# Depthwise-convolution taps 1 to 3 of the mixer moved from the Vector engine to GpSimd, with a scratch tile and its semaphore

A Trainium2 kernel in raw Bass, reviewed for correctness before it was run.

## The reference

~~~python
import math
import jax, jax.numpy as jnp
from jax import lax
import numpy as np
D_MODEL = 1024
BATCH = 1
SEQ = 256
DEPTH = 2
CHUNK = 64
D_MIX = D_MODEL
D_A = 3 * D_MIX // 8
A_BLOCK_DIM = 64
A_BLOCKS = D_A // A_BLOCK_DIM
CONV_WIDTH = 4
RG_C = 8.0
B_HEAD_DIM = 64
D_B = 3 * D_MIX // 8
B_HEADS = D_B // B_HEAD_DIM
Q_BLOCK = 128
D_C = D_MIX - D_A - D_B
C_GROUP = 16
C_GROUPS = D_C // C_GROUP
C_STATE = 64
N_IN = 2 * D_A + 3 * D_B + B_HEADS + D_C
D_FF = 2816
ALPHA = (2 * DEPTH) ** 0.25
BETA = (8 * DEPTH) ** -0.25
LN_EPS = 1e-5
RMS_EPS = 1e-6
kernel_name = "hybrid_rglru_fox_s5_macaron_deepnorm"
def layer_norm(x, g, b):
    xf = x.astype(jnp.float32)
    mu = jnp.mean(xf, axis=-1, keepdims=True)
    var = jnp.mean(jnp.square(xf - mu), axis=-1, keepdims=True)
    return ((xf - mu) * lax.rsqrt(var + LN_EPS) * g + b).astype(x.dtype)
def rms_norm(x, g):
    xf = x.astype(jnp.float32)
    return xf * lax.rsqrt(jnp.mean(xf * xf, axis=-1, keepdims=True) + RMS_EPS) * g
def swiglu(x, w_gate, w_up, w_down):
    return (jax.nn.silu(x @ w_gate) * (x @ w_up)) @ w_down
def causal_depthwise_conv(x, w, b):
    s = x.shape[1]
    xp = jnp.pad(x, ((0, 0), (CONV_WIDTH - 1, 0), (0, 0)))
    out = b
    for k in range(CONV_WIDTH):
        out = out + w[k] * xp[:, k:k + s]
    return out
def linear_scan(a, b):
    def combine(left, right):
        a_l, b_l = left
        a_r, b_r = right
        return a_l * a_r, a_r * b_l + b_r
    return lax.associative_scan(combine, (a, b), axis=1)[1]
def rg_lru(x, w_a, b_a, w_x, b_x, lam):
    bsz, s, _ = x.shape
    xb = x.reshape(bsz, s, A_BLOCKS, A_BLOCK_DIM)
    r = jax.nn.sigmoid(jnp.einsum('bshi,hij->bshj', xb, w_a).reshape(bsz, s, D_A) + b_a)
    i = jax.nn.sigmoid(jnp.einsum('bshi,hij->bshj', xb, w_x).reshape(bsz, s, D_A) + b_x)
    log_a = -RG_C * r * jax.nn.softplus(-lam)
    a = jnp.exp(log_a)
    gated = jnp.sqrt(-jnp.expm1(2.0 * log_a)) * (i * x)
    return linear_scan(a, gated)
def forgetting_attention(q, k, v, log_f):
    s = q.shape[2]
    scale = B_HEAD_DIM ** -0.5
    c = jnp.cumsum(log_f, axis=-1)
    outs = []
    for blk in range(s // Q_BLOCK):
        q0 = blk * Q_BLOCK
        q1 = q0 + Q_BLOCK
        qb = q[:, :, q0:q1]
        kb = k[:, :, :q1]
        vb = v[:, :, :q1]
        logits = jnp.einsum('bhqd,bhkd->bhqk', qb, kb) * scale
        logits = logits + (c[:, :, q0:q1, None] - c[:, :, None, :q1])
        mask = (q0 + jnp.arange(Q_BLOCK))[:, None] >= jnp.arange(q1)[None, :]
        logits = jnp.where(mask, logits, -jnp.inf)
        p = jax.nn.softmax(logits, axis=-1)
        outs.append(jnp.einsum('bhqk,bhkd->bhqd', p, vb))
    return jnp.concatenate(outs, axis=2)
def s5_ssm(u, a_re, a_im, log_dt, b_re, b_im, c_re, c_im, d, w_glu):
    f32 = jnp.float32
    bsz, s, _ = u.shape
    lam = lax.complex(a_re.astype(f32), a_im.astype(f32))
    dt = jnp.exp(log_dt.astype(f32))[:, None]
    a_bar = jnp.exp(lam * dt)
    b_bar = ((a_bar - 1.0) / lam)[:, :, None] * lax.complex(b_re.astype(f32), b_im.astype(f32))
    c_mat = lax.complex(c_re.astype(f32), c_im.astype(f32))
    ug = u.astype(f32).reshape(bsz, s, C_GROUPS, C_GROUP)
    bu = jnp.einsum('bsgc,gpc->bsgp', ug.astype(jnp.complex64), b_bar)
    a_seq = jnp.broadcast_to(a_bar, (1, s, C_GROUPS, C_STATE))
    h = linear_scan(a_seq, bu)
    y = jnp.einsum('bsgp,gcp->bsgc', h, c_mat).real + d.astype(f32).reshape(C_GROUPS, C_GROUP) * ug
    y = jax.nn.gelu(y.reshape(bsz, s, D_C))
    return y * jax.nn.sigmoid(y @ w_glu.astype(f32))
def hybrid_mixer(x, w_in, conv_w, conv_b, rg_w_a, rg_b_a, rg_w_x, rg_b_x, rg_lambda, fox_b_f,
                 s5_a_re, s5_a_im, s5_log_dt, s5_b_re, s5_b_im, s5_c_re, s5_c_im, s5_d, s5_w_glu,
                 mix_norm_g, w_out):
    f32 = jnp.float32
    bsz, s, _ = x.shape
    z = x @ w_in
    cuts = [int(v) for v in np.cumsum([D_A, D_A, D_B, D_B, D_B, B_HEADS])]
    a_x, a_gate, q, k, v, f_logit, c_u = jnp.split(z, cuts, axis=-1)
    xa = causal_depthwise_conv(a_x, conv_w, conv_b).astype(f32)
    out_a = jax.nn.gelu(a_gate.astype(f32)) * rg_lru(xa, rg_w_a, rg_b_a, rg_w_x, rg_b_x, rg_lambda)
    def heads(t):
        return t.astype(f32).reshape(bsz, s, B_HEADS, B_HEAD_DIM).transpose(0, 2, 1, 3)
    log_f = jax.nn.log_sigmoid(f_logit.astype(f32) + fox_b_f).transpose(0, 2, 1)
    out_b = forgetting_attention(heads(q), heads(k), heads(v), log_f)
    out_b = out_b.transpose(0, 2, 1, 3).reshape(bsz, s, D_B)
    out_c = s5_ssm(c_u, s5_a_re, s5_a_im, s5_log_dt, s5_b_re, s5_b_im, s5_c_re, s5_c_im, s5_d, s5_w_glu)
    g_a, g_b, g_c = jnp.split(mix_norm_g, [D_A, D_A + D_B])
    o = jnp.concatenate([rms_norm(out_a, g_a), rms_norm(out_b, g_b), rms_norm(out_c, g_c)], axis=-1)
    return o.astype(x.dtype) @ w_out
def setup_inputs(seed: int = 0) -> dict:
    key = jax.random.key(seed)
    ks = jax.random.split(key, 40)
    L = DEPTH
    f32 = jnp.float32
    def nrm(k, shape, scale):
        return scale * jax.random.normal(k, shape, f32)
    u_a = jax.random.uniform(ks[11], (L, D_A), f32, minval=0.9, maxval=0.999)
    a0 = u_a ** (1.0 / RG_C)
    rg_lambda = jnp.log(a0) - jnp.log1p(-a0)
    s5_a_im = jnp.pi * jnp.arange(C_STATE, dtype=f32)[None, None, :] + nrm(ks[14], (L, C_GROUPS, C_STATE), 0.01)
    s5_log_dt = jax.random.uniform(ks[15], (L, C_GROUPS), f32, minval=math.log(1e-3), maxval=math.log(1e-1))
    return {
        'x': jax.random.normal(ks[0], (BATCH, SEQ, D_MODEL), f32),
        'ffn1_w_gate': nrm(ks[1], (L, D_MODEL, D_FF), D_MODEL ** -0.5),
        'ffn1_w_up': nrm(ks[2], (L, D_MODEL, D_FF), D_MODEL ** -0.5),
        'ffn1_w_down': nrm(ks[3], (L, D_FF, D_MODEL), BETA * D_FF ** -0.5),
        'ln1_g': 1.0 + nrm(ks[4], (L, D_MODEL), 0.02),
        'ln1_b': nrm(ks[5], (L, D_MODEL), 0.02),
        'w_in': nrm(ks[6], (L, D_MODEL, N_IN), D_MODEL ** -0.5),
        'conv_w': nrm(ks[7], (L, CONV_WIDTH, D_A), CONV_WIDTH ** -0.5),
        'conv_b': nrm(ks[8], (L, D_A), 0.02),
        'rg_w_a': nrm(ks[9], (L, A_BLOCKS, A_BLOCK_DIM, A_BLOCK_DIM), A_BLOCK_DIM ** -0.5),
        'rg_b_a': nrm(ks[10], (L, D_A), 0.02),
        'rg_w_x': nrm(ks[12], (L, A_BLOCKS, A_BLOCK_DIM, A_BLOCK_DIM), A_BLOCK_DIM ** -0.5),
        'rg_b_x': nrm(ks[16], (L, D_A), 0.02),
        'rg_lambda': rg_lambda,
        'fox_b_f': 2.0 + nrm(ks[17], (L, B_HEADS), 0.1),
        's5_a_re': -0.5 + nrm(ks[13], (L, C_GROUPS, C_STATE), 0.01),
        's5_a_im': s5_a_im,
        's5_log_dt': s5_log_dt,
        's5_b_re': nrm(ks[18], (L, C_GROUPS, C_STATE, C_GROUP), (2 * C_GROUP) ** -0.5),
        's5_b_im': nrm(ks[19], (L, C_GROUPS, C_STATE, C_GROUP), (2 * C_GROUP) ** -0.5),
        's5_c_re': nrm(ks[20], (L, C_GROUPS, C_GROUP, C_STATE), (2 * C_STATE) ** -0.5),
        's5_c_im': nrm(ks[21], (L, C_GROUPS, C_GROUP, C_STATE), (2 * C_STATE) ** -0.5),
        's5_d': nrm(ks[22], (L, D_C), 1.0),
        's5_w_glu': nrm(ks[23], (L, D_C, D_C), D_C ** -0.5),
        'mix_norm_g': 1.0 + nrm(ks[24], (L, D_MIX), 0.02),
        'w_out': nrm(ks[25], (L, D_MIX, D_MODEL), BETA * D_MIX ** -0.5),
        'ln2_g': 1.0 + nrm(ks[26], (L, D_MODEL), 0.02),
        'ln2_b': nrm(ks[27], (L, D_MODEL), 0.02),
        'ffn2_w_gate': nrm(ks[28], (L, D_MODEL, D_FF), D_MODEL ** -0.5),
        'ffn2_w_up': nrm(ks[29], (L, D_MODEL, D_FF), D_MODEL ** -0.5),
        'ffn2_w_down': nrm(ks[30], (L, D_FF, D_MODEL), BETA * D_FF ** -0.5),
        'ln3_g': 1.0 + nrm(ks[31], (L, D_MODEL), 0.02),
        'ln3_b': nrm(ks[32], (L, D_MODEL), 0.02),
    }
def reference(x, ffn1_w_gate, ffn1_w_up, ffn1_w_down, ln1_g, ln1_b,
              w_in, conv_w, conv_b, rg_w_a, rg_b_a, rg_w_x, rg_b_x, rg_lambda, fox_b_f,
              s5_a_re, s5_a_im, s5_log_dt, s5_b_re, s5_b_im, s5_c_re, s5_c_im, s5_d, s5_w_glu,
              mix_norm_g, w_out, ln2_g, ln2_b,
              ffn2_w_gate, ffn2_w_up, ffn2_w_down, ln3_g, ln3_b):
    for l in range(DEPTH):
        x = layer_norm(ALPHA * x + 0.5 * swiglu(x, ffn1_w_gate[l], ffn1_w_up[l], ffn1_w_down[l]),
                       ln1_g[l], ln1_b[l])
        mix = hybrid_mixer(x, w_in[l], conv_w[l], conv_b[l], rg_w_a[l], rg_b_a[l], rg_w_x[l], rg_b_x[l],
                           rg_lambda[l], fox_b_f[l],
                           s5_a_re[l], s5_a_im[l], s5_log_dt[l], s5_b_re[l], s5_b_im[l],
                           s5_c_re[l], s5_c_im[l], s5_d[l], s5_w_glu[l],
                           mix_norm_g[l], w_out[l])
        x = layer_norm(ALPHA * x + mix, ln2_g[l], ln2_b[l])
        x = layer_norm(ALPHA * x + 0.5 * swiglu(x, ffn2_w_gate[l], ffn2_w_up[l], ffn2_w_down[l]),
                       ln3_g[l], ln3_b[l])
    return x
_drawn_inputs = setup_inputs
def setup_inputs(seed=0):
    import zlib
    import numpy as np
    out = dict(_drawn_inputs(seed))
    spreads = {}
    factors = {'rg_b_a': 8.0,
     'rg_b_x': 8.0,
     'fox_b_f': 34.304,
     's5_a_re': 64.0,
     's5_a_im': 31.384,
     's5_log_dt': 32.416,
     's5_b_re': 44.44,
     's5_b_im': 43.672,
     's5_c_re': 45.376,
     's5_c_im': 45.264,
     'mix_norm_g': 5.567}
    for name, (base, spread) in spreads.items():
        noise = np.random.default_rng([zlib.crc32(name.encode()), seed]).standard_normal(out[name].shape)
        drawn = base * np.exp(spread * noise) if base else spread * noise
        out[name] = __import__('jax').numpy.asarray(drawn.astype(out[name].dtype))
    for name, factor in factors.items():
        out[name] = (out[name] * factor).astype(out[name].dtype)
    return out
~~~

## The kernel before

This version passed the check below.

Parts that the change does not touch are left out, as marked.

~~~python
from contextlib import ExitStack
from collections import namedtuple
import math
import concourse.bass as bass
from concourse import mybir
ALU = mybir.AluOpType
ACT = mybir.ActivationFunctionType
F32 = mybir.dt.float32
F32R = mybir.dt.float32r
I32 = mybir.dt.int32
P = 128
DEPTH, SEQ, DM, DFF = 2, 256, 1024, 2816
KD = DM // P
TT = SEQ // P
DA = DB = 384
DC = 256
HEADS, HD = 6, 64
CGROUP, CSTATE = 16, 64
S5_TILES = (DC // CGROUP) * CSTATE // P
BLK = 4
NBLK = SEQ // BLK
CH = 2 * CGROUP
NIN = 2 * DA + 3 * DB + HEADS + DC
ALPHA = (2 * DEPTH) ** 0.25
LN_EPS, RMS_EPS, RG_C = 1e-5, 1e-6, 8.0
PC = 256
PAIRS = DFF // PC
RING = 5
FFN_N = 3 * PAIRS
MIX_N = 13
LAYER_N = 2 * FFN_N + MIX_N
FFN_BASE = (0, FFN_N + MIX_N)
MIX_BASE = FFN_N
LEAD = 2
QK_PIECE = 5
# ... lines 36 to 47 left out
QCOL = 2 * DA
ZPIECES = [4 * DA, 4 * DA + PC, NIN - DC, 0, PC, None, None, None, 2 * PC]
WOUT_ROWS = [3 * PC, 0, PC, 2 * PC]
VT_W = DB - PC + HEADS
ROW = {}
_at = 0
for _name, _n in (("a_re", 8), ("a_im", 8), ("conv_w", 12), ("conv_b", 3), ("b_a", 3), ("b_x", 3), ("lam", 3),
                  ("mix_g", 8), ("unused", 16), ("log_dt", 8)):
    ROW[_name] = _at
    _at += _n
NPAR = _at
N_PARAM_DMAS = 20
PAR_V_ANGLE = 11
PAR_V_DONE = 47
LN_BANKS = [[(4, 5), (6, 7)], [(4, 5), (0, 1)], [(4, 5), (0, 1)]]
TAB_C = 4
TAB_B = TAB_C + 4 + 9 + 18
TAB_CPOW = TAB_B + 24
TAB_DONE = TAB_CPOW + 1 + 10 + 11 * 6
ACT_TILES = 5
RG_V_OM = 1
MATS = 6
RG_V_GATED = 7
F_V_DONE = 17
S5_V_DONE = 10
XTOK_SCALED = (2, 4, 6)
def trunk(nc, x, w, out):
    ctx = ExitStack()
    with ctx:
        ctx.enter_context(nc.allow_non_contiguous_dma(reason="small parameters"))
        def sb(name, shape, dt=F32):
            return ctx.enter_context(nc.sbuf_tensor(name, shape, dt))
        def shared(plain, rounded, shape):
            with nc.sbuf_tensor(plain, shape, F32) as first:
# ... lines 82 to 89 left out
        xn = sb("xn", [P, TT, DM])
        lngb = sb("lngb", [P, 2, DM])
        act_hi = sb("act_hi", [P, ACT_TILES, SEQ], F32R)
        act_lo = sb("act_lo", [P, ACT_TILES, SEQ], F32R)
# ... lines 94 to 119 left out
        bf = sb("bf", [P, HEADS])
        ax = sb("ax", [P, 3, SEQ + 3])
        qT = sb("qT", [P, 3, SEQ])
        kpad = sb("kpad", [P, HEADS, SEQ])
        mixbuf = sb("mixbuf", [P, 9, SEQ])
        uT = sb("uT", [P, 2, SEQ])
        xa, xa_r = shared("xa", "xa_r", [P, 3, SEQ])
        rgbuf, rgbuf_r = shared("rgbuf", "rgbuf_r", [P, 9, SEQ])
        gin, gin_r = shared("gin", "gin_r", [P, 2, 2 * SEQ])
# ... lines 129 to 149 left out
        cnat = gflat[:, 768:1024].rearrange("p (a b n) -> p a b n", a=2, b=2)
        dgd = xa[:, 2, :].rearrange("p (i n) -> p i n", i=S5_TILES)
        crow = mixbuf[:, 3, :]
        btmp = xa[:, 0:2, :].rearrange("p a (b c) -> p (a b) c", c=CGROUP).rearrange("p (a b) c -> p a b c", a=4)
        ptmp = xn[:, 0, :].rearrange("p (a i n) -> p a i n", a=4, i=S5_TILES)
        ksb = xn[0:CH, 1, :].rearrange("p (i n) -> p i n", i=S5_TILES)
        s5_t = xn[:, :, :].rearrange("p t n -> p (t n)").rearrange("p (a n) -> p a n", a=4)
        prob = [lngb[:, 0, i * 384:(i + 1) * 384] for i in range(2)]
        probT = [lngb[:, 1, i * 384:(i + 1) * 384] for i in range(2)]
        qf = xT_f[:, :, :, :].rearrange("p c a n -> p (c a n)").rearrange("p (h n) -> p h n", h=4)
        def block_moves(engine, i):
# ... lines 161 to 174 left out
                return xa_r[:, 0:2, :], gin_r[:, 0, :].rearrange("p (a n) -> p a n", a=2)
            o = 2 * (q % 2)
            return act_hi[:, o:o + 2, :], act_lo[:, o:o + 2, :]
        def out_tile(tile):
            if tile == ACT_TILES:
                return rgbuf_r[:, 3, :], rgbuf_r[:, 6, :]
            o = tile if tile < ACT_TILES else tile - ACT_TILES - 1
            return act_hi[:, o, :], act_lo[:, o, :]
        squared = (gs, osq, ig)
        banks = ctx.enter_context(nc.psum_tensor("bank", [P, 8, 512], F32))
        bank = [banks[:, i, :] for i in range(8)]
        def sem(name):
            return ctx.enter_context(nc.semaphore(name))
        x_loaded = [sem(f"x_loaded{t}") for t in range(TT)]
        const_pool = sem("const_pool")
        const_vec = sem("const_vec")
        raw_loaded = [sem(f"raw_loaded{s}") for s in range(RING)]
        hi_done = sem("hi_done")
        low_copied = sem("low_copied")
        parts_added = sem("parts_added")
        lo_done = sem("lo_done")
        pieces_used = sem("pieces_used")
        lngb_loaded = sem("lngb_loaded")
        params_loaded = sem("params_loaded")
        x0_transposed = sem("x0_transposed")
        x_in_hi = sem("x_in_hi")
        x_in_lo = sem("x_in_lo")
        c_turned = sem("c_turned")
        cpow_ready = sem("cpow_ready")
        b_turned = sem("b_turned")
        bst_ready = sem("bst_ready")
        k_summed = sem("k_summed")
        k_evac = sem("k_evac")
        k_diag = sem("k_diag")
        kst_ready = sem("kst_ready")
        u4_ready = sem("u4_ready")
        s_summed = sem("s_summed")
        y_summed = sem("y_summed")
        y_gelu = sem("y_gelu")
        half_loaded = sem("half_loaded")
        half_hi = sem("half_hi")
        half_lo = sem("half_lo")
        out_ready = sem("out_ready")
        stored = sem("stored")
        table_loaded = sem("table_loaded")
        dt_spread = sem("dt_spread")
        par_turned = sem("par_turned")
        par_ready = sem("par_ready")
        ys_gelu = sem("ys_gelu")
        glu_ready = sem("glu_ready")
        glu_sig = sem("glu_sig")
        sqrt_done = sem("sqrt_done")
        gate_gelu = sem("gate_gelu")
        c_ready = sem("c_ready")
        q_ones = sem("q_ones")
        f_evac = sem("f_evac")
        oc_done = sem("oc_done")
        decay_tanh = sem("decay_tanh")
        c_evac = sem("c_evac")
        Layer = namedtuple("Layer", (
            "par_v", "par_a", "tab_step", "tok_ready", "hid_turned", "silu_done", "hid_done", "hid_hi", "hid_lo", "y_ready", "ln_v", "mv_ready", "std_ready", "xn_ready",
            "xT_turned", "xT_hi_done", "xT_lo_done", "xtok_step", "z_half", "z_evac",
            "conv_first", "conv_step", "gates_ready", "gate_sig", "decay_done",
            "rg_v", "s5_v", "dgd_ready",
            "f_v", "f_a",             "c_loaded", "s_ready", "l_done", "nmx_done", "p_done", "rrec_done", "pn_done", "pt_ready", "pt_evac",
            "pv_done", "ob_evac", "o_hi", "o_lo", "o_sq", "ss_ready", "gstd_done", "grstd_done", "proj_ready",
            "proj_evac"))
        of_layer = [Layer(*(sem(f"{n}{l}") for n in Layer._fields)) for l in range(DEPTH)]
        def used(L, pos):
            return L * LAYER_N + pos + 1
        def gate_sums_done(L, f, q):
            return 2 * ((PAIRS - 1) * (2 * L + f) + q) - 1
        def up_sums_done(L, f, q):
            return gate_sums_done(L, f, q) + 1
        def silu_count(f, q):
            return f * (PAIRS + 1) + q + 2
        gate_w = [w[f"ffn{f}_w_gate"].rearrange("l (k p) (j n) -> l j p k n", p=P, n=PC) for f in (1, 2)]
# ... lines 252 to 255 left out
        def piece(t, n, k, cols):
            return t[:, slot(n), 0:k * cols].rearrange("p (k n) -> p k n", n=cols)
        def prow(name, n):
            return par[:, ROW[name] + n:ROW[name] + n + 1]
        LN_NAMES = ("ln1", "ln2", "ln3")
        V_EVENTS = (0, 1, 2, 3)
        X_BANKS = (4, 5, 0, 1)
        TOK_BANKS = ((6, 7), (4, 5))
# ... lines 264 to 267 left out
        PROJ_BANKS = ((3, 0, 1, 6), (7, 3, 6, 7), (0, 1, 3, 2))
        def proj_bank(g, q):
            return PROJ_BANKS[g][q]
        PROJ_BEFORE = {(1, 1): (0, 0), (2, 0): (0, 1), (2, 1): (0, 2), (1, 2): (0, 3), (1, 3): (1, 0), (2, 2): (1, 1)}
        PROJ_DONE = {(0, 0): 1, (0, 1): 2, (0, 2): 3, (1, 0): 4, (1, 1): 5, (2, 0): 6, (2, 1): 7, (1, 2): 8, (1, 3): 9,
                     (2, 2): 10}
        PROJ_ADDED = {(0, 0): 1, (0, 1): 2, (0, 2): 3, (0, 3): 4, (1, 0): 5, (1, 1): 6, (2, 0): 7, (2, 1): 8, (1, 2): 9,
# ... lines 275 to 277 left out
        def _(sp):
# ... lines 279 to 288 left out
            def small(L):
                rows = {"a_re": "s5_a_re", "a_im": "s5_a_im", "lam": "rg_lambda", "conv_w": "conv_w",
                        "conv_b": "conv_b", "b_a": "rg_b_a", "b_x": "rg_b_x", "mix_g": "mix_norm_g"}
                todo = [(dtrow[64:72, :], w["s5_log_dt"].rearrange("l (t g) -> l t g", g=2)[L]),
                        (dd[0:CH, :], w["s5_d"].rearrange("l (i p) -> l p i", p=CH)[L])]
                for name, key in rows.items():
                    src = w[key]
                    if name == "conv_w":
                        src = src.rearrange("l k (t n) -> l (k t) n", n=P)
                    elif key in ("s5_a_re", "s5_a_im"):
# ... lines 299 to 313 left out
            def ffn(L, f):
# ... lines 315 to 326 left out
                def down(q):
                    load(base + down_pos(f, q), down_w[f][L, q], 2, DM)
                if L or f:
                    gate(0)
                up(0)
# ... lines 332 to 368 left out
        def _(pool):
# ... lines 370 to 374 left out
            pool.memset(eps[:, 1:2], RMS_EPS).then_inc(const_pool, 1)
            pool.memset(ax[:, :, 0:3], 0.0).then_inc(const_pool, 1)
            pool.memset(parR[:, :], 0.0).then_inc(const_pool, 1)
            pool.memset(wrg[:, :, :, :], 0.0).then_inc(const_pool, 1)
# ... lines 379 to 394 left out
            for L in range(DEPTH):
# ... lines 396 to 398 left out
                def load_gb(n):
                    for h, k in enumerate("gb"):
                        src = w[f"{LN_NAMES[n]}_{k}"][L]
                        src = src.rearrange("(o n) -> o n", o=1).to_broadcast([P, DM])
                        pool.dma_start(lngb[:, h, :], src).then_inc(lngb_loaded, 16)
                def scale_rows(owner, n):
                    for t in range(TT):
# ... lines 406 to 457 left out
                    tab(pool.tensor_tensor(im_out, ptmp[:, 2], ptmp[:, 3], ALU.add if sign > 0 else ALU.subtract))
                for b in range(BLK - 1, 0, -1):
                    old, new = slice(b * CH, (b + 1) * CH), slice((b - 1) * CH, b * CH)
                    times_a(bpow[:, 0, :, old], bpow[:, 1, :, old], bpow[:, 0, :, new], bpow[:, 1, :, new], 1)
                assert tabs[0] == TAB_B, tabs
                pool.wait_ge(cpow_ready, 2 * L + 2)
                for b in range(BLK):
                    times_a(cpow[:, 0, :, b, :], cpow[:, 1, :, b, :], cpow[:, 0, :, b + 1, :], cpow[:, 1, :, b + 1, :], -1)
                assert tabs[0] == TAB_CPOW, tabs
                tab(pool.tensor_scalar(dec[:, :, 1:], spread(25, NBLK - 1), 1.0, 1.0, ALU.mult, ALU.mult), settle=False)
                cw, sw = pq[:, 10, :], pq[:, 11, :]
                def double():
                    nonlocal cw, sw
                    tab(pool.tensor_tensor(wp[:, 2, :], cw, cw, ALU.mult), settle=False)
                    tab(pool.tensor_tensor(wp[:, 3, :], sw, sw, ALU.mult), settle=False)
                    tab(pool.tensor_tensor(wp[:, 4, :], cw, sw, ALU.mult))
                    tab(pool.tensor_tensor(wp[:, 0, :], wp[:, 2, :], wp[:, 3, :], ALU.subtract), settle=False)
                    tab(pool.tensor_tensor(wp[:, 1, :], wp[:, 4, :], wp[:, 4, :], ALU.add))
                    cw, sw = wp[:, 0, :], wp[:, 1, :]
                double()
                double()
                n = 1
                while n < NBLK:
                    cb = cw.rearrange("p (a o) -> p a o", o=1).to_broadcast([P, 8, n])
                    sbr = sw.rearrange("p (a o) -> p a o", o=1).to_broadcast([P, 8, n])
                    t0, t1 = ptmp[:, 0, :, 0:n], ptmp[:, 1, :, 0:n]
                    tab(pool.tensor_tensor(ct[:, :, n:2 * n], ct[:, :, 0:n], cb, ALU.mult), settle=False)
                    tab(pool.tensor_tensor(st[:, :, n:2 * n], st[:, :, 0:n], cb, ALU.mult), settle=False)
                    tab(pool.tensor_tensor(t0, st[:, :, 0:n], sbr, ALU.mult), settle=False)
                    tab(pool.tensor_tensor(t1, ct[:, :, 0:n], sbr, ALU.mult))
                    tab(pool.tensor_tensor(ct[:, :, n:2 * n], ct[:, :, n:2 * n], t0, ALU.subtract), settle=False)
                    tab(pool.tensor_tensor(st[:, :, n:2 * n], st[:, :, n:2 * n], t1, ALU.add))
                    double()
                    n *= 2
                assert tabs[0] == TAB_DONE, tabs
                scale_rows(ly, 0)
                pool.wait_ge(ly.xT_lo_done, 4)
                pool.memset(qf[:, :, :], 1.0).then_inc(q_ones, 1)
                def attn_scale(h):
                    pool.wait_ge(ly.rrec_done, h + 1)
                    pool.tensor_scalar(prob[h % 2][:, 0:P], prob[h % 2][:, 0:P], rrec[:, h, 0:1], 1.0, ALU.mult,
                                       ALU.mult).then_inc(ly.pn_done, 1)
                    pool.tensor_scalar(prob[h % 2][:, P:], prob[h % 2][:, P:], rrec[:, h, 1:2], 1.0, ALU.mult,
                                       ALU.mult).then_inc(ly.pn_done, 1)
                def squares(g, src, n):
                    for t in range(n):
                        if g == 1:
                            pool.wait_ge(ly.rg_v, RG_V_GATED + t)
                        elif g == 2:
                            pool.wait_ge(ly.ob_evac, t + 1)
                        pool.tensor_tensor(squared[g][:, t, :], src(t), src(t), ALU.mult)\
                            .then_inc(ly.o_sq, 1)
                pool.wait_ge(y_gelu, L + 1)
                for i in (2, 3):
                    block_moves(pool, i)
                pool.wait_ge(ys_gelu, 16 * L + 16)
                attn_scale(0)
                attn_scale(1)
                pool.wait_ge(oc_done, 2 * L + 2)
                squares(0, lambda t: uT[:, t, :], 2)
                attn_scale(2)
                attn_scale(3)
                attn_scale(4)
                attn_scale(5)
                squares(1, lambda t: gg[:, t, :], 3)
                squares(2, head_out, 3)
                pool.wait_ge(ly.pv_done, HEADS)
                load_gb(1)
                scale_rows(ly, 1)
                load_gb(2)
        @block.scalar
        def _(act):
            A = nc.scalar
            def split_hi(n, cols=slice(None)):
                act.wait_ge(raw_loaded[slot(n)], loaded(n))
                A.activation(piece(whi, n, 8, PC)[:, :, cols], piece(raw, n, 8, PC)[:, :, cols], ACT.Copy).then_inc(hi_done, 1)
            act.wait_ge(const_pool, 11)
            A.activation(std[:, 0:1], eps[:, 0:1], ACT.Silu).then_inc(table_loaded, 1)
            for e in range(4):
                act.wait_ge(x0_transposed, e + 1)
                A.activation(xT_hi[:, 4 * (e % 2):4 * (e % 2) + 4, (e // 2) * P:(e // 2 + 1) * P],
                             bank[X_BANKS[e]][:, :].rearrange("p (a n) -> p a n", a=4), ACT.Copy).then_inc(x_in_hi, 1)
                if e == 1:
                    act.wait_ge(half_loaded, 16)
                    A.activation(whi[:, 0, 0:4 * PC], raw[:, 0, 0:4 * PC], ACT.Copy).then_inc(half_hi, 1)
            act.wait_ge(raw_loaded[0], 16)
            A.activation(whi[:, 0, 4 * PC:], raw[:, 0, 4 * PC:], ACT.Copy).then_inc(hi_done, 1)
            for L in range(DEPTH):
                ly, prev = of_layer[L], of_layer[L - 1] if L else None
                base = L * LAYER_N
                def ahead(n):
# ... lines 549 to 687 left out
                def evac(e, dst, fn=ACT.Copy, **kw):
                    z_wait(e)
                    A.activation(dst, bank[z_bank(e)][:, 0:SEQ], fn, **kw).then_inc(ly.z_evac, 1)
                def blocks_in():
                    z_wait(5)
# ... lines 693 to 700 left out
                def query_out(e, p):
                    z_wait(e)
                    act.wait_ge(q_ones, L + 1)
                    for h in (2 * p, 2 * p + 1):
                        ins = A.activation(qpad(h)[head_rows(h), :], bank[z_bank(e)][head_rows(h), 0:SEQ], ACT.Copy,
                                           scale=HD ** -0.5)
                    ins.then_inc(ly.z_evac, 1)
                def key_out(e, p):
                    z_wait(e)
                    for h in (2 * p, 2 * p + 1):
                        ins = A.activation(kpad[head_rows(h), h, :], bank[z_bank(e)][head_rows(h), 0:SEQ], ACT.Copy)
                    ins.then_inc(ly.z_evac, 1)
                def values_out(t):
                    z_wait(t)
                    A.activation(vv[:, t, 0:PC], bank[2 * t][:, 0:PC], ACT.Copy).then_inc(ly.z_evac, 1)
                    z_wait(2 + t)
                    A.activation(flog[:, t, :], bank[2 * t + 1][:, DB - PC:VT_W], ACT.Copy).then_inc(f_evac, 1)
                    A.activation(vv[:, t, PC:], bank[2 * t + 1][:, 0:DB - PC], ACT.Copy).then_inc(ly.z_evac, 1)
                def conv_tap(f):
                    act.wait_ge(ly.z_evac, 5 + f)
                    A.activation(xa[:, f, :], ax[:, f, 0:SEQ], ACT.Identity, bias=prow("conv_b", f),
                                 scale=prow("conv_w", f)).then_inc(ly.conv_first, 1)
                def gate_sigmoids(f):
                    act.wait_ge(ly.gates_ready, f + 1)
                    A.activation(av[:, f, :], bank[3][:, 0:SEQ], ACT.Sigmoid, bias=prow("b_a", f)).then_inc(ly.gate_sig, 1)
                    A.activation(ig[:, f, :], bank[3][:, SEQ:], ACT.Sigmoid, bias=prow("b_x", f)).then_inc(ly.gate_sig, 1)
                    act.wait_ge(ly.gate_sig, 2 * f + 1)
                    A.activation(th[:, f, :], av[:, f, :], ACT.Tanh, scale=rg[:, 13, f:f + 1]).then_inc(decay_tanh, 1)
# ... lines 729 to 732 left out
                def out_hi(tile, src):
# ... lines 734 to 739 left out
                    g = {0: 6, 1: 7}.get(tile, tile - 2)
                    A.activation(out_tile(tile)[0], src, ACT.Copy, scale=prow("mix_g", g)).then_inc(ly.o_hi, 1)
                def group_std(g, n):
                    act.wait_ge(ly.ss_ready, g + 1)
# ... lines 744 to 769 left out
                ahead_mix(3)
                evac(6, ax[:, 0, 3:])
                conv_tap(0)
                evac(7, ax[:, 1, 3:])
                conv_tap(1)
                ahead_mix(4)
                evac(8, ax[:, 2, 3:])
                conv_tap(2)
                evac(9, gg[:, 0, :])
# ... lines 779 to 846 left out
        def _(vec):
            V = nc.vector
# ... lines 849 to 870 left out
            for L in range(DEPTH):
# ... lines 872 to 1051 left out
                def layer_norm(n):
# ... lines 1053 to 1066 left out
                    def normalise(t):
# ... lines 1068 to 1070 left out
                        for h in range(2):
                            cols = slice(h * 512, (h + 1) * 512)
                            lnstep(V.scalar_tensor_tensor(xn[:, t, cols], xtok[:, t, cols], mv[:, t, 0:1],
                                                          lngb[:, 0, cols], ALU.subtract, ALU.mult))
                            if h == 0:
                                vec.wait_ge(ly.std_ready, TT * n + t + 1)
                                lnstep(V.reciprocal(rstd[:, t:t + 1], std[:, t:t + 1]))
                            settle()
                            V.scalar_tensor_tensor(xn[:, t, cols], xn[:, t, cols], rstd[:, t:t + 1],
                                                   lngb[:, 1, cols], ALU.mult, ALU.add).then_inc(ly.xn_ready, 1)
                    def finish(t):
                        vec.wait_ge(lngb_loaded, 96 * (L + 1))
                        vec.wait_ge(ly.mv_ready, TT * n + t + 1)
                        for h in range(2):
                            cols = slice(h * 512, (h + 1) * 512)
                            lnstep(V.scalar_tensor_tensor(xn[:, t, cols], xtok[:, t, cols], mv[:, t, 0:1],
                                                          lngb[:, 0, cols], ALU.subtract, ALU.mult))
                        vec.wait_ge(ly.std_ready, TT * n + t + 1)
                        lnstep(V.reciprocal(rstd[:, t:t + 1], std[:, t:t + 1]))
                        settle()
                        for h in range(2):
                            cols = slice(h * 512, (h + 1) * 512)
                            V.scalar_tensor_tensor(xtok[:, t, cols], xn[:, t, cols], rstd[:, t:t + 1],
                                                   lngb[:, 1, cols], ALU.mult, ALU.add).then_inc(out_ready, 1)
                    def statistics(t):
                        settle()
# ... lines 1097 to 1100 left out
                            vec.wait_ge(ly.xT_hi_done, 2 * (TT * n + t) + b + 1)
                            rows = slice(4 * b, 4 * b + 4)
                            V.tensor_tensor(xT_lo[:, rows, tok],
                                            bank[LN_BANKS[n][t][b]].rearrange("p (a n) -> p a n", a=4),
                                            xT_hi[:, rows, tok].bitcast(F32), ALU.subtract)\
                                .then_inc(ly.xT_lo_done if n < 2 else x_in_lo, 1)
                    if n == 0:
                        vec.wait_ge(ly.tab_step, TAB_DONE)
                    if n != 1:
                        vec.wait_ge(ly.xtok_step, XTOK_SCALED[n])
                    residual(0, 0)
                    residual(0, 1)
                    if n == 2 and L == DEPTH - 1:
                        statistics(0)
                        finish(0)
                        residual(1, 0)
                        residual(1, 1)
                        statistics(1)
                        finish(1)
                        return
                    normalise(0)
                    if n == 0:
                        split_lo(base + FFN_N + 1, slice(0, VT_W))
                    elif n == 1:
                        proj_add(1, (2, 3))
                    else:
                        ahead(base + LAYER_N + 1)
                    lower_rows(0)
                    residual(1, 0)
                    residual(1, 1)
                    normalise(1)
                    lower_rows(1)
                if L == 0:
                    split_lo(1)
                ffn(0)
                layer_norm(0)
                def ahead_mix(m):
                    split_lo(base + MIX_BASE + m + LEAD)
                def conv(f):
                    for k in range(1, 4):
                        if k == 1:
                            vec.wait_ge(ly.conv_first, f + 1)
                        else:
                            vec.wait_ge(ly.conv_step, 3 * f + k - 1)
                        V.scalar_tensor_tensor(xa[:, f, :], ax[:, f, k:k + SEQ], prow("conv_w", 3 * k + f),
                                               xa[:, f, :], ALU.mult, ALU.add).then_inc(ly.conv_step, 1)
                s5n = [0]
                def s5step(ins):
                    s5n[0] += 1
                    ins.then_inc(ly.s5_v, 1)
                def s5_done():
                    vec.wait_ge(ly.s5_v, s5n[0])
                cosines = ct[:, :, :].rearrange("p i j -> p (i j)").rearrange("p (o n) -> p o n", o=1)\
                    .to_broadcast([P, 2, 2 * SEQ])
                sines = st[:, :, :].rearrange("p i j -> p (i j)").rearrange("p (o n) -> p o n", o=1)\
                    .to_broadcast([P, 2, 2 * SEQ])
                decay = dec[:, :, :].rearrange("p i j -> p (i j)")
                def s5_turn_back():
                    vec.wait_ge(s_summed, L + 1)
                    vec.wait_ge(ly.tab_step, TAB_DONE)
                    vec.wait_ge(ly.xtok_step, XTOK_SCALED[1])
                    vec.wait_ge(ly.xT_turned, 4)
                    s5step(V.tensor_tensor(s5_t[:, 0:2, :], banks[:, 2:4, :], cosines, ALU.mult))
                    s5step(V.tensor_tensor(s5_t[:, 2:4, :], banks[:, 2:4, :], sines, ALU.mult))
                    s5_done()
                    s5step(V.tensor_tensor(gin[:, 0, :], s5_t[:, 0, :], s5_t[:, 3, :], ALU.add))
                    s5step(V.tensor_tensor(gin[:, 1, :], s5_t[:, 1, :], s5_t[:, 2, :], ALU.subtract))
                def s5_scans():
                    s5_done()
                    for r in range(2):
                        s5step(V.tensor_tensor_scan(s5_t[:, r, :], decay, gin[:, r, :], 0.0, ALU.mult, ALU.add))
                def s5_turn_on():
                    s5_done()
                    s5step(V.tensor_tensor(s5_t[:, 2:4, :], s5_t[:, 0:2, :], cosines, ALU.mult))
                    s5step(V.tensor_tensor(gin[:, :, :], s5_t[:, 0:2, :], sines, ALU.mult))
                    s5_done()
                    s5step(V.tensor_tensor(s5_t[:, 0, :], s5_t[:, 2, :], gin[:, 1, :], ALU.subtract))
                    s5step(V.tensor_tensor(s5_t[:, 1, :], s5_t[:, 3, :], gin[:, 0, :], ALU.add))
                    assert s5n[0] == S5_V_DONE
                rgn = [0]
                def rgstep(ins, wait=True):
                    rgn[0] += 1
                    ins.then_inc(ly.rg_v, 1)
                    if wait:
                        vec.wait_ge(ly.rg_v, rgn[0])
                def rg_mid():
# ... lines 1187 to 1189 left out
                    assert rgn[0] == RG_V_OM
                    vec.wait_ge(ly.conv_step, 9)
                    rgstep(V.tensor_tensor(ig[:, :, :], ig[:, :, :], xa[:, :, :], ALU.mult))
                def rg_end():
                    vec.wait_ge(sqrt_done, L + 1)
                    rgstep(V.tensor_tensor(ig[:, :, :], ig[:, :, :], th[:, :, :], ALU.mult))
                    for f in range(3):
                        rgstep(V.tensor_tensor_scan(xa[:, f, :], av[:, f, :], ig[:, f, :], 0.0, ALU.mult, ALU.add),
                               wait=False)
                def rg_gate(f):
                    vec.wait_ge(ly.rg_v, RG_V_OM + 3 + f)
                    if f:
                        vec.wait_ge(ly.z_evac, 14 + f)
                    else:
                        vec.wait_ge(gate_gelu, L + 1)
                    rgstep(V.tensor_tensor(gg[:, f, :], gg[:, f, :], xa[:, f, :], ALU.mult), wait=False)
                fn_ = [0]
                def fstep(ins):
# ... lines 1208 to 1219 left out
                def forget_series():
                    log1p_series(fstep, fx[:, 5], fx[:, 6], fx[:, 7])
                    fstep(V.tensor_tensor(fx[:, 7], fx[:, 7], fx[:, 3], ALU.add))
                    fstep(V.tensor_scalar(logf[:, :, :], fx[:, 7], -1.0, None, ALU.mult))
                    assert fn_[0] == F_V_DONE, fn_
                def blocks_out():
                    vec.wait_ge(y_gelu, L + 1)
                    for i in (0, 1):
                        block_moves(V, i)
                def attn_logits(h):
                    vec.wait_ge(ly.s_ready, h + 1)
                    if h >= 2:
                        vec.wait_ge(ly.pt_ready, h - 1)
                    S = bank[6 + h % 2]
                    V.tensor_tensor_reduce(prob[h % 2][:, 0:P], S[:, 0:P], mask[:, P:], 1.0, -3e38, ALU.add, ALU.max,
                                           mx[:, h, 0:1]).then_inc(ly.l_done, 1)
                    V.tensor_tensor_reduce(prob[h % 2][:, P:], S[:, P:384], mask[:, :], 1.0, -3e38, ALU.add, ALU.max,
                                           mx[:, h, 1:2]).then_inc(ly.l_done, 1)
                    vec.wait_ge(ly.l_done, 2 * h + 2)
                    V.tensor_scalar(nmx[:, h, :], mx[:, h, :], -1.0, None, ALU.mult).then_inc(ly.nmx_done, 1)
                def attn_recip(h):
                    vec.wait_ge(ly.p_done, 2 * h + 2)
                    V.reciprocal(rrec[:, h, :], rsum[:, h, :]).then_inc(ly.rrec_done, 1)
                def out_lo(tile, src):
                    vec.wait_ge(ly.o_hi, tile + 1)
                    g = {0: 6, 1: 7}.get(tile, tile - 2)
                    hi, lo = out_tile(tile)
                    V.scalar_tensor_tensor(lo, src, prow("mix_g", g), hi.bitcast(F32), ALU.mult, ALU.subtract)\
                        .then_inc(ly.o_lo, 1)
                def group_rstd(g):
                    vec.wait_ge(ly.gstd_done, g + 1)
                    V.reciprocal(grstd[:, g, :], gstd[:, g, :]).then_inc(ly.grstd_done, 1)
                ahead_mix(0)
                ahead_mix(1)
                forget()
                ahead_mix(2)
                forget_log()
                forget_series()
                conv(0)
                ahead_mix(3)
                s5_turn_back()
                s5_scans()
                s5_turn_on()
                conv(1)
                conv(2)
                ahead_mix(4)
                ahead_mix(5)
                attn_logits(0)
                attn_logits(1)
                blocks_out()
                attn_recip(0)
                attn_recip(1)
                ahead_mix(6)
                ahead_mix(7)
                attn_logits(2)
                attn_logits(3)
                vec.wait_ge(glu_sig, L + 1)
                for m in range(2):
                    V.tensor_tensor(uT[:, m, :], gs[:, m, :], gin[:, m, 0:SEQ], ALU.mult).then_inc(oc_done, 1)
                ahead_mix(8)
                attn_recip(2)
                attn_recip(3)
                rg_mid()
                attn_logits(4)
                attn_logits(5)
                out_lo(0, uT[:, 0, :])
                out_lo(1, uT[:, 1, :])
                ahead_mix(9)
                attn_recip(4)
                attn_recip(5)
                rg_end()
                group_rstd(0)
                rg_gate(0)
                rg_gate(1)
                ahead_mix(10)
                rg_gate(2)
                out_lo(2, gg[:, 0, :])
                proj_add(0, (0, 1))
                for t in range(1, 3):
                    out_lo(2 + t, gg[:, t, :])
                proj_add(0, (2, 3))
                ahead_mix(11)
                out_lo(5, head_out(0))
# ... lines 1303 to 1312 left out
        def _(pe):
            T = nc.tensor
# ... lines 1315 to 1327 left out
            for L in range(DEPTH):
# ... lines 1329 to 1444 left out
                def ffn(f):
# ... lines 1446 to 1488 left out
                    ins.then_inc(pieces_used, 1)
                    turned = f == 0 or L < DEPTH - 1
                    down_rows(f, ends[1], 1, 0)
                    if turned:
# ... lines 1493 to 1509 left out
                def z_free(e):
                    if e >= 6:
                        pe.wait_ge(ly.z_evac, {6: 1, 7: 2}.get(e, e - 3))
                def z_event(e, part=range(KD)):
                    n0, h = base + MIX_BASE + e // 2, e % 2
# ... lines 1515 to 1528 left out
                def s5_inputs():
                    pe.wait_ge(u4_ready, 16 * L + 16)
                    pe.wait_ge(ly.z_evac, 4)
                    for i in range(S5_TILES):
                        for r in range(2):
# ... lines 1534 to 1546 left out
                def gates(f):
                    pe.wait_ge(ly.conv_step, 3 * f + 3)
                    if f:
                        pe.wait_ge(ly.gate_sig, 2 * f)
                    else:
                        pe.wait_ge(ly.s5_v, 2)
                    for a in range(2):
                        ins = T.matmul(bank[3][:, a * SEQ:(a + 1) * SEQ], wrg[:, a, f, :], xa[:, f, :], start=True, stop=True)
                    ins.then_inc(ly.gates_ready, 1)
                def forget_sums():
# ... lines 1557 to 1560 left out
                def scores(h):
                    if h == 0:
                        pe.wait_ge(ly.c_loaded, 16 * HEADS)
                    if h % 2 == 0:
                        pe.wait_ge(ly.z_evac, 10 + h)
                    if h >= 2:
                        pe.wait_ge(ly.l_done, 2 * h - 2)
                    S = bank[6 + h % 2]
# ... lines 1569 to 1610 left out
                def proj_free(g, q):
                    if (g, q) == (0, 0):
                        pe.wait_ge(ly.gate_sig, 6)
                    elif g == 0 and q < 3:
                        pe.wait_ge(ly.z_evac, 14 + q)
                    elif (g, q) in ((0, 3), (1, 0)):
                        pe.wait_ge(ly.l_done, 2 * HEADS)
# ... lines 1618 to 1717 left out
def build(nc, shapes, out_shape):
    w = {}
    for name, shape in shapes.items():
        w[name] = nc.dram_tensor(f"in_{name}", shape, F32, kind="ExternalInput").ap()
    out = nc.dram_tensor("out", out_shape, F32, kind="ExternalOutput").ap()
# ... lines 1723 to 1733 left out
~~~

## The change

The last three taps of the causal convolution run as fused multiply-adds on the Vector queue, before and after the S5 scans. The change moves them to GpSimd, which is otherwise waiting for `y_gelu` at that point. Each tap becomes a per-partition scale into a scratch tile, then an add into `xa`. The scratch takes the quarter of the layer-norm gain row that the attention probabilities leave unused, so no SBUF is added.

~~~diff
--- before.py
+++ after.py
@@ -209,8 +209,9 @@
         kst_ready = sem("kst_ready")
         u4_ready = sem("u4_ready")
         s_summed = sem("s_summed")
         y_summed = sem("y_summed")
+        conv_scaled = sem("conv_scaled")
         y_gelu = sem("y_gelu")
         half_loaded = sem("half_loaded")
         half_hi = sem("half_hi")
         half_lo = sem("half_lo")
@@ -492,8 +493,19 @@
                 assert tabs[0] == TAB_DONE, tabs
                 scale_rows(ly, 0)
                 pool.wait_ge(ly.xT_lo_done, 4)
                 pool.memset(qf[:, :, :], 1.0).then_inc(q_ones, 1)
+                def conv(f):
+                    tap = lngb[:, 0, 3 * SEQ:]
+                    for k in range(1, 4):
+                        if f or k > 1:
+                            pool.wait_ge(ly.conv_step, 3 * f + k - 1)
+                        pool.tensor_scalar(tap, ax[:, f, k:k + SEQ], prow("conv_w", 3 * k + f), 1.0, ALU.mult, ALU.mult)\
+                            .then_inc(conv_scaled, 1)
+                        if k == 1:
+                            pool.wait_ge(ly.conv_first, f + 1)
+                        pool.wait_ge(conv_scaled, 9 * L + 3 * f + k)
+                        pool.tensor_tensor(xa[:, f, :], xa[:, f, :], tap, ALU.add).then_inc(ly.conv_step, 1)
                 def attn_scale(h):
                     pool.wait_ge(ly.rrec_done, h + 1)
                     pool.tensor_scalar(prob[h % 2][:, 0:P], prob[h % 2][:, 0:P], rrec[:, h, 0:1], 1.0, ALU.mult,
                                        ALU.mult).then_inc(ly.pn_done, 1)
@@ -506,8 +518,12 @@
                         elif g == 2:
                             pool.wait_ge(ly.ob_evac, t + 1)
                         pool.tensor_tensor(squared[g][:, t, :], src(t), src(t), ALU.mult)\
                             .then_inc(ly.o_sq, 1)
+                for f in range(3):
+                    pool.wait_ge(ly.z_evac, 5 + f)
+                    conv(f)
+                pool.wait_ge(ly.conv_step, 9)
                 pool.wait_ge(y_gelu, L + 1)
                 for i in (2, 3):
                     block_moves(pool, i)
                 pool.wait_ge(ys_gelu, 16 * L + 16)
@@ -1135,16 +1151,8 @@
                 ffn(0)
                 layer_norm(0)
                 def ahead_mix(m):
                     split_lo(base + MIX_BASE + m + LEAD)
-                def conv(f):
-                    for k in range(1, 4):
-                        if k == 1:
-                            vec.wait_ge(ly.conv_first, f + 1)
-                        else:
-                            vec.wait_ge(ly.conv_step, 3 * f + k - 1)
-                        V.scalar_tensor_tensor(xa[:, f, :], ax[:, f, k:k + SEQ], prow("conv_w", 3 * k + f),
-                                               xa[:, f, :], ALU.mult, ALU.add).then_inc(ly.conv_step, 1)
                 s5n = [0]
                 def s5step(ins):
                     s5n[0] += 1
                     ins.then_inc(ly.s5_v, 1)
@@ -1254,15 +1262,12 @@
                 forget()
                 ahead_mix(2)
                 forget_log()
                 forget_series()
-                conv(0)
                 ahead_mix(3)
                 s5_turn_back()
                 s5_scans()
                 s5_turn_on()
-                conv(1)
-                conv(2)
                 ahead_mix(4)
                 ahead_mix(5)
                 attn_logits(0)
                 attn_logits(1)
~~~

## The check

The check is the build for the chip, then a run in the instruction-level simulator with its race detector on. The run must end, and the outputs must be finite and agree with the reference within bounds. The ways it can end:

A. it passes
B. a data race: two accesses to the same memory (SBUF, PSUM or DRAM) that nothing orders, a PSUM bank conflict among them
C. a semaphore race: a wait that different increments can meet, or an increment or clear that is not ordered with a wait and can change what the wait sees
D. deadlock or hang: instructions wait on each other for ever, whether the build finds the cycle, the simulator stops, or the run times out
E. NaN or inf turns up in an output or on the way
F. wrong values: finite, but they differ from the reference by more than the check allows
G. a read of memory that was never written or still holds another tile's data, or an access out of bounds
H. the build refuses the kernel: no space, an operand or instruction that the hardware rules do not allow, or a check of the builder such as low-precision accumulation
I. the chip stops the program with an error

## The review, before the run

**Scratch tile `tap = lngb[:, 0, 3 * SEQ:]` (least trusted).** It covers columns 768 to 1023 of row 0.
- `prob` takes columns 0 to 767 of row 0 and `probT` lies in row 1, so the attention tiles do not overlap it.
- The earlier reader is `normalise` of layer norm 0, which reads `lngb[:, 0, cols]`. GpSimd has already passed `pool.wait_ge(ly.xT_lo_done, 4)`. The fourth increment follows `xn_ready` for the second token tile, its PE turn, the ScalarE copy and the Vector subtract. Both gain reads of that tile are finished by then, the first through `settle()`.
- The next writer is the `load_gb(1)` DMA. It comes after `pool.wait_ge(ly.conv_step, 9)`, so the last add has read `tap`.
- An alias of these 256 columns in the lines left out would break this. The visible alias block shows none.

**Reuse of `tap` between taps.** The scale for (f, k) waits on `conv_step >= 3f+k-1`, the add that read the previous contents. Only f=0, k=1 skips this wait, and nothing in that layer used `tap` before it. The add waits on `conv_scaled >= 9L+3f+k`. Nine scales per layer give values 1 to 9, then 10 to 18, which matches. Each increment is separated from the next by a wait, so no wait can be met by a different increment.

**`ax`.** ScalarE writes `ax[:, f, 3:]`, and GpSimd waits on `z_evac >= 5+f`. This is the same number `conv_tap` already uses for that row. The zeroed columns 0 to 2 come from the opening GpSimd memset. They are ordered through `const_pool`, ScalarE and the chain to `xT_lo_done`. The widest slice is 3 to 258, inside `SEQ + 3`. In layer 1 ScalarE rewrites `ax` only after `gates_ready`, which follows `conv_step`, which follows the scale that read it.

**`xa`.** ScalarE writes tap 0, and the first add waits on `conv_first >= f+1`. Later adds follow a `conv_step` wait on the preceding add. PE reads after `conv_step >= 3f+3`. Vector reads after its existing `vec.wait_ge(ly.conv_step, 9)` in `rg_mid`, and its scans overwrite `xa` only later. That wait was on Vector's own work before; it now correctly covers GpSimd.

**`par`.** GpSimd reads the `conv_w` columns. Its table work already depends on values Vector derived from the same transposed parameters. The next layer's rewrite comes after Vector's `conv_step` wait or ScalarE's `gates_ready` wait.

**Ordering Vector loses.** Vector no longer waits on `conv_first`.
- `s5_turn_back` still waits for `s_summed`, `TAB_DONE`, `XTOK_SCALED[1]` and `xT_turned`, which cover banks 2 and 3, `xn` and `gin`.
- `attn_logits(0)` waits on `s_ready`. PE raises that after `z_evac` 10, later than the lost `z_evac` 7.

**Deadlock.** GpSimd now blocks on `z_evac` 5 to 7 and `conv_first` before `y_gelu`. Could a producer of those need later GpSimd work?
- `pn_done` needs `attn_logits`, and the full `ys_gelu` count needs Vector's `blocks_out`. In the old order both came after `conv(2)` on Vector, hence after `z_evac` 7.
- So nothing ahead of `z_evac` 7 can depend on them.
- `q_ones` is raised before the convolution. PE `gates(0)` needs `s5_v >= 2`, and Vector reaches that without the convolution.

**Build rules.** All GpSimd operands are SBUF, with no PSUM. The `tensor_scalar` form with a pointer scalar and 1.0 matches `attn_scale`. The listed semaphores come to about 150 with the new one, under the 256 on the core, of which some are reserved. How many are reserved is not visible here. `xa` feeds the gate matmuls as plain F32, as before.

**Numerics.** `ax*w + xa` is now two float32 instructions in the same tap order. Any difference is at rounding level.

Chances: A 84%, B 6%, C 2%, D 3%, E 0.5%, F 1.5%, G 1%, H 1.5%, I 0.5%.
Forecast: A

## The result

The version passed the check. It also gave the right result on a Trainium2 chip.

## An earlier try

An earlier version of this change failed with a data race:

~~~text
RaceCondition: Serialization hazard (Pool instruction with Q7 core 4 writing SBUF partitions 64-79 then Pool instruction with Q7 core 0 writing SBUF partitions 64-79): the earlier instruction is Pool instruction #186 and engine Pool is only synchronized with Pool instructions through #185 when the current instruction issues; two Q7 cores both reading, or both writing, the same 16 SBUF partitions at the same time can corrupt data and hang the Pool engine (seen on trn2 hardware). Make the Pool engine wait for the earlier instruction's completion before it issues the current one.
Earlier instruction:
I-711 :  PL TensorTensor wait:S[conv_scaled]>=9 out=[dt.float32@xa_set+512:[[768, 128], [1, 256]]] in=[dt.float32@xa_set+512:[[768, 128], [1, 256]], dt.float32@lngb_set+768:[[2048, 128], [1, 256]]] op=AluOpType.add  update:S[conv_step0]++1
Current instruction:
I-713 :  PL TensorCopy wait:S[y_gelu]>=1 out=[dt.float32@gs_set+32768:[[512, 32], [4, 128]]] in=[dt.float32@gin_set+128:[[1024, 32], [256, 2], [1, 64]]]  update:S[ys_gelu]++1
~~~

From that version to this one:

~~~diff
--- before.py
+++ after.py
@@ -516,18 +516,19 @@
                         if g == 1:
                             pool.wait_ge(ly.rg_v, RG_V_GATED + t)
                         elif g == 2:
                             pool.wait_ge(ly.ob_evac, t + 1)
                         pool.tensor_tensor(squared[g][:, t, :], src(t), src(t), ALU.mult)\
                             .then_inc(ly.o_sq, 1)
                 for f in range(3):
                     pool.wait_ge(ly.z_evac, 5 + f)
                     conv(f)
+                pool.wait_ge(ly.conv_step, 9)
                 pool.wait_ge(y_gelu, L + 1)
                 for i in (2, 3):
                     block_moves(pool, i)
                 pool.wait_ge(ys_gelu, 16 * L + 16)
                 attn_scale(0)
                 attn_scale(1)
                 pool.wait_ge(oc_done, 2 * L + 2)
                 squares(0, lambda t: uT[:, t, :], 2)
                 attn_scale(2)
~~~

## Which parts matter

Each of these was run through the same check:

- the change without its part at lines 510 to 510 (from `pool.wait_ge(y_gelu, L + 1)`) of the kernel before: deadlocked ("DeadlockException: Deadlock detected! / simulate(): machine quiescent with 37 timeline(s) still parked — deadlock: /   core 0 I-10013: parked on DeviceAcquire { device: Engine { engine: DVE, component: WAIT_STAGE }, role: OTHER, parts: DeviceParts { mask: 65535, mode: 0 } }")
- the change without its part at lines 1139 to 1146 (from `def conv(f):`) of the kernel before: passed the check

## Why

The version passes because every new access on GpSimd is ordered by a count that only the right instruction can complete. The riskiest spot is the line after the convolution loop.

**The wait before the block moves.** `pool.wait_ge(ly.conv_step, 9)` is the only line that separates this version from the earlier try, which failed. In that run the earlier instruction waits for `conv_scaled` >= 9. With `9 * L + 3 * f + k` this is L=0, f=2, k=3, the last add of layer 0. The next writer is a TensorCopy that reads `gin` from partition 0 and writes `gs` from partition 64 (32768 / 512).

The two writes share no bytes, since `xa` and `gs` are different tensors. The clash is between Q7 cores. In the add, core 4 writes its own partitions 64-79. In the copy, core 0 carries its rows into partitions 64-79.

The report says Pool was synchronized only through #185, so neither program order nor `y_gelu` covered add #186. The Trainium skill's GPSIMD Engine Reference agrees that consecutive Pool instructions are no barrier between cores. With the wait, all nine adds have completed before a move issues. On the far side, `pool.wait_ge(ys_gelu, 16 * L + 16)` already separated the moves from `attn_scale`.

**Inside the convolution.** Scale and add both run on matching partitions, so no core crosses into another's rows. What must be ordered is the data.
- The add waits for `conv_scaled` >= `9 * L + 3 * f + k`, so `tap` is complete. This semaphore is shared by both layers. Without `9 * L`, layer 1's waits would be met by layer 0's nine increments (not run).
- The next scale waits for `conv_step` >= `3 * f + k - 1`, so `tap` has been read before it is overwritten. Dropping that wait would leave only Pool program order between the add's read of `tap` and the overwrite (not run).
- `pool.wait_ge(ly.conv_first, f + 1)` puts ScalarE's tap 0 in `xa` before the first add.

**`ax`.** The four evacuations in `values_out` bring `z_evac` to 4, and rows 0 to 2 of `ax` bring it to 5, 6 and 7. This matches `pool.wait_ge(ly.z_evac, 5 + f)`.

**`tap` in `lngb`.** Columns 768 to 1023 of row 0 lie outside `prob`. The `xT_lo_done` wait follows the layer-norm reads. Before `load_gb(1)` there is also the `pv_done` wait. Earlier on Pool, `squares(1, ...)` waits for `rg_v` counts that Vector raises after its own `conv_step` wait in `rg_mid`, so the new line is not the only order there.

**The consumers.** PE still waits for `3 * f + 3` and Vector for 9. With the calls left out, `conv_step` never rises on any queue, and the run deadlocked. In code order, GpSimd would raise it before `pool.wait_ge(y_gelu, L + 1)`. PE waits for 3 in `gates(0)`, and Vector waits for 9 in `rg_mid`, after `attn_logits(3)`. Neither count can be met. The message shows a DVE instruction parked, but not at which wait. Vector may have stopped earlier, behind PE.

Leaving the old Vector `def conv(f):` in place passed: nothing calls it.

**Not settled.** No run removed a single `conv_scaled`, `z_evac` or `conv_first` wait. The earlier try stopped in layer 0, so it says nothing of layer 1. No timing is shown.

## On a chip

For this version little stays open, since it also gave the right result on a Trainium2 chip. Nothing shown says whether the earlier try would have failed there: the tool message says such an overlap can corrupt data and hang the Pool engine, and one right run of the ordered version does not measure that.

## The review in hindsight

The forecast was right, and the counts of `conv_scaled`, `conv_step` and `z_evac` that carried it hold. The deadlock argument also held: nothing GpSimd now waits for needs its later work.

There is a real gap. The review met the decisive line and gave it a smaller job: "It comes after `pool.wait_ge(ly.conv_step, 9)`, so the last add has read `tap`." It checked order buffer by buffer and never asked about the Pool instruction that directly follows the last add. The earlier try shows that the line keeps two Q7 cores from writing partitions 64-79 at once, in different tensors, which a check by bytes cannot see.

The body of `block_moves` is left out, so the destination partitions could not be read. The visible place to ask was the step from `conv(f)` to `block_moves(pool, i)`. The old `ys_gelu` wait after those moves was a hint that they need fencing.

## What to carry to other kernels

When work moves onto GpSimd, look at the Pool instructions before it and after it that no completion wait separates from it, not just the nearest one, even where they share no bytes. If one of them moves data between partitions, two Q7 cores can touch the same 16 partitions; where both read or both write them, a wait that covers the earlier instruction's completion, or an explicit drain, must stand between. A wait on another engine's semaphore serves only if its chain includes that completion. When a producer moves to another queue, check also that every count its consumers wait for is still raised.
